# Strassen stages reworked: new signs of the operand sums, new weight granule layout, partial sums formed during loading, SBUF pools re-divided

A Trainium2 kernel in Tile, reviewed for correctness before it was run.

## The reference

~~~python
import math
import jax, jax.numpy as jnp
from jax import lax
import numpy as np
D_MODEL = 2048
BATCH = 1
SEQ = 512
DEPTH = 1
CONV_WIDTH = D_MODEL // 2
CONV_KERNEL = 31
POOL_WIDTH = D_MODEL // 2
POOL_WINDOWS = (2, 4, 8, 16)
N_POOL_GROUPS = len(POOL_WINDOWS)
POOL_GROUP = POOL_WIDTH // N_POOL_GROUPS
POOL_OUT_GROUP = D_MODEL // N_POOL_GROUPS
MAX_WINDOW = max(POOL_WINDOWS)
N_BRANCHES = 2
IN_COLS = 2 * CONV_WIDTH + POOL_WIDTH + N_BRANCHES * D_MODEL
FFN_HIDDEN = int(math.ceil(8 * D_MODEL / 3 / 256)) * 256
DEEPNORM_ALPHA = (2.0 * DEPTH) ** 0.25
DEEPNORM_BETA = (8.0 * DEPTH) ** -0.25
LN_EPS = 1e-5
kernel_name = "hybrid_conv_pool_gated_deepnorm"
def layer_norm(x, g, b):
    xf = x.astype(jnp.float32)
    mu = jnp.mean(xf, axis=-1, keepdims=True)
    xc = xf - mu
    var = jnp.mean(xc * xc, axis=-1, keepdims=True)
    y = xc * lax.rsqrt(var + LN_EPS) * g.astype(jnp.float32) + b.astype(jnp.float32)
    return y.astype(x.dtype)
def conformer_conv_branch(u_glu, dw_kernel, dw_bias, ln_g, ln_b, w_conv_out):
    a, gate = jnp.split(u_glu, 2, axis=-1)
    u = a * jax.nn.sigmoid(gate)
    u = lax.conv_general_dilated(
        u, dw_kernel[:, None, :].astype(u.dtype),
        window_strides=(1,), padding=[(CONV_KERNEL - 1, 0)],
        dimension_numbers=("NWC", "WIO", "NWC"),
        feature_group_count=CONV_WIDTH) + dw_bias
    u = layer_norm(u, ln_g, ln_b)
    u = jax.nn.silu(u)
    return jnp.einsum("bsc,cd->bsd", u, w_conv_out)
def multiscale_pool_branch(u, w_pool, pool_scale):
    B, S, _ = u.shape
    ug = u.reshape(B, S, N_POOL_GROUPS, POOL_GROUP).astype(jnp.float32)
    cs = jnp.cumsum(ug, axis=1)
    cs_pad = jnp.concatenate(
        [jnp.zeros((B, MAX_WINDOW, N_POOL_GROUPS, POOL_GROUP), jnp.float32), cs], axis=1)
    pos = jnp.arange(S, dtype=jnp.float32)[None, :, None]
    pooled = []
    for i, w in enumerate(POOL_WINDOWS):
        lagged = lax.dynamic_slice_in_dim(cs_pad[:, :, i], MAX_WINDOW - w, S, axis=1)
        count = jnp.minimum(pos + 1.0, float(w))
        mean = (cs[:, :, i] - lagged) / count
        pooled.append(mean - ug[:, :, i])
    pooled = jnp.stack(pooled, axis=2).astype(u.dtype)
    y = jnp.einsum("bsgc,gcd->bsgd", pooled, w_pool)
    return y.reshape(B, S, D_MODEL) * pool_scale
def setup_inputs(seed: int = 0) -> dict:
    key = jax.random.key(seed)
    ks = jax.random.split(key, 17)
    L, D = DEPTH, D_MODEL
    f32 = jnp.float32
    nrm = lambda k, shape, s: jax.random.normal(k, shape, f32) * s
    return {
        "x": jax.random.normal(ks[0], (BATCH, SEQ, D), f32),
        "w_in": nrm(ks[1], (L, D, IN_COLS), D ** -0.5),
        "dw_kernel": nrm(ks[2], (L, CONV_KERNEL, CONV_WIDTH), CONV_KERNEL ** -0.5),
        "dw_bias": nrm(ks[3], (L, CONV_WIDTH), 0.02),
        "conv_ln_g": 1.0 + nrm(ks[4], (L, CONV_WIDTH), 0.02),
        "conv_ln_b": nrm(ks[5], (L, CONV_WIDTH), 0.02),
        "w_conv_out": nrm(ks[6], (L, CONV_WIDTH, D), CONV_WIDTH ** -0.5),
        "w_pool": nrm(ks[7], (L, N_POOL_GROUPS, POOL_GROUP, POOL_OUT_GROUP), POOL_GROUP ** -0.5),
        "pool_scale": 1.0 + nrm(ks[8], (L, D), 0.02),
        "w_out": nrm(ks[9], (L, D, D), D ** -0.5 * DEEPNORM_BETA),
        "ln1_g": 1.0 + nrm(ks[10], (L, D), 0.02),
        "ln1_b": nrm(ks[11], (L, D), 0.02),
        "w_ffn_in": nrm(ks[12], (L, D, 2 * FFN_HIDDEN), D ** -0.5),
        "w_ffn_out": nrm(ks[13], (L, FFN_HIDDEN, D), FFN_HIDDEN ** -0.5 * DEEPNORM_BETA),
        "ln2_g": 1.0 + nrm(ks[14], (L, D), 0.02),
        "ln2_b": nrm(ks[15], (L, D), 0.02),
    }
def reference(x, w_in, dw_kernel, dw_bias, conv_ln_g, conv_ln_b, w_conv_out,
              w_pool, pool_scale, w_out, ln1_g, ln1_b, w_ffn_in, w_ffn_out,
              ln2_g, ln2_b):
    h = x
    c0 = 2 * CONV_WIDTH
    c1 = c0 + POOL_WIDTH
    for l in range(DEPTH):
        proj = jnp.einsum("bsd,de->bse", h, w_in[l])
        u_conv = proj[..., :c0]
        u_pool = proj[..., c0:c1]
        gates = jax.nn.sigmoid(proj[..., c1:])
        g_conv, g_pool = jnp.split(gates, N_BRANCHES, axis=-1)
        y_conv = conformer_conv_branch(u_conv, dw_kernel[l], dw_bias[l],
                                       conv_ln_g[l], conv_ln_b[l], w_conv_out[l])
        y_pool = multiscale_pool_branch(u_pool, w_pool[l], pool_scale[l])
        merged = g_conv * y_conv + g_pool * y_pool
        mix = jnp.einsum("bsd,de->bse", merged, w_out[l])
        h = layer_norm(DEEPNORM_ALPHA * h + mix, ln1_g[l], ln1_b[l])
        gu = jnp.einsum("bsd,df->bsf", h, w_ffn_in[l])
        g, up = jnp.split(gu, 2, axis=-1)
        f = jnp.einsum("bsf,fd->bsd", jax.nn.silu(g) * up, w_ffn_out[l])
        h = layer_norm(DEEPNORM_ALPHA * h + f, ln2_g[l], ln2_b[l])
    return h
_first_inputs = setup_inputs
def setup_inputs(seed=0):
    import zlib
    import numpy as np
    out = dict(_first_inputs(seed))
    spreads = {}
    factors = {'dw_bias': 8.0,
     'conv_ln_g': 8.0,
     'conv_ln_b': 8.0,
     'pool_scale': 8.0,
     'ln1_g': 2.75,
     'ln1_b': 2.788,
     'ln2_g': 2.782,
     'ln2_b': 2.75}
    for name, (base, spread) in spreads.items():
        noise = np.random.default_rng([zlib.crc32(name.encode()), seed]).standard_normal(out[name].shape)
        drawn = base * np.exp(spread * noise) if base else spread * noise
        out[name] = __import__('jax').numpy.asarray(drawn.astype(out[name].dtype))
    for name, factor in factors.items():
        out[name] = (out[name] * factor).astype(out[name].dtype)
    return out
_narrow_inputs = setup_inputs
def setup_inputs(seed=0):
    out = dict(_narrow_inputs(seed))
    wider = {'conv_ln_g': 4.59, 'conv_ln_b': 4.26, 'pool_scale': 3.69, 'ln2_g': 3.12, 'ln2_b': 3.13}
    for name, times in wider.items():
        mean = out[name].mean()
        out[name] = (mean + times * (out[name] - mean)).astype(out[name].dtype)
    return out
_drawn_inputs = setup_inputs
def setup_inputs(seed=0):
    import zlib
    import numpy as np
    out = dict(_drawn_inputs(seed))
    spreads = {}
    factors = {}
    for name, (base, spread) in spreads.items():
        noise = np.random.default_rng([zlib.crc32(name.encode()), seed]).standard_normal(out[name].shape)
        drawn = base * np.exp(spread * noise) if base else spread * noise
        out[name] = __import__('jax').numpy.asarray(drawn.astype(out[name].dtype))
    for name, factor in factors.items():
        out[name] = (out[name] * factor).astype(out[name].dtype)
    return out
~~~

## The kernel before

This version passed the check below.

~~~python
from contextlib import ExitStack
import numpy as np
import concourse.bass as bass
import concourse.tile as tile
from concourse import mybir
from concourse._compat import with_exitstack
from concourse.masks import make_identity
F32 = mybir.dt.float32
F32R = mybir.dt.float32r
I32 = mybir.dt.int32
AF = mybir.ActivationFunctionType
ALU = mybir.AluOpType
PSUM = bass.MemoryType.PSUM
DRAM = bass.MemoryType.DRAM
P = 128
D = 2048
S = 512
H = S // 2
CW = 1024
TAPS = 31
HID = 5632
WINDOWS = (2, 4, 8, 16)
ALPHA = 2.0 ** 0.25
EPS = 1e-5
KT = D // P
TB = S // P
NCH = D // 512
NSUB = HID // 256
FO_RUNS = (5, 5, 5, 5, 2)
EARLY = 3
PLAIN = 3
TAPS_AHEAD = 6
C_DW = 0
C_DWB = C_DW + 8 * TAPS
C_CG = C_DWB + 8
C_CB = C_CG + 8
C_PS = C_CB + 8
C_G1 = C_PS + 16
C_B1 = C_G1 + 16
C_RC = C_B1 + 16
C_END = C_RC + 4 * 16
@with_exitstack
def block_kernel(ctx, tc, xT, x, w1, wgs, wpool, wconv, wout, wfs, wfo, prm, rows, out):
    nc = tc.nc
    const = ctx.enter_context(tc.tile_pool(name="const", bufs=1))
    dp = ctx.enter_context(tc.tile_pool(name="pairs", bufs=46))
    up = ctx.enter_context(tc.tile_pool(name="units", bufs=10))
    small = ctx.enter_context(tc.tile_pool(name="small", bufs=3))
    dram = ctx.enter_context(tc.tile_pool(name="dram", bufs=1, space=DRAM))
    pp = ctx.enter_context(tc.tile_pool(name="ps", bufs=8, space=PSUM))
    def pair(dt=F32, shape=(2, 512)):
        return dp.tile([P, *shape], dt, tag="d", name="d")
    def unit(dt=F32, shape=(512,)):
        return up.tile([P, *shape], dt, tag="u", name="u")
    def bank():
        return pp.tile([P, 512], F32, tag="ps", name="ps")
    ident = const.tile([P, P], F32, name="ident")
    make_identity(nc, ident)
    pr = const.tile([P, C_END], F32, name="pr")
    def col(c):
        return pr[:, c:c + 1]
    def f32(t):
        return t.bitcast(F32)
    def split_into(hi, lo, src, engine=None):
        nc.scalar.copy(hi, src)
        (engine or nc.vector).tensor_tensor(lo, src, f32(hi), op=ALU.subtract)
    def split(src, engine=None):
        shape = src.shape[1:]
        hi, lo = pair(F32R, shape), pair(F32R, shape)
        split_into(hi, lo, src, engine)
        return hi, lo
    def halves(ts):
        return [t[:, i, :] for t in ts for i in range(2)]
    blocks = []
    def stretch(ap, *lead):
        at = len(blocks)
        blocks.extend(ap[lead + (g,)] for g in range(ap.shape[len(lead)]))
        return at
    use = {}
    for g in range(4):
        use["glu", g] = stretch(w1, g)
    for g in range(PLAIN):
        use["gate", g] = stretch(w1, 4 + g)
    strassen = []
    strassen_order = [8, 9] + list(range(PLAIN, 8))
    for i, g in enumerate(strassen_order):
        use["gate", g] = stretch(wgs, i)
    strassen.append(range(use["gate", strassen_order[0]], len(blocks)))
    for g in range(4):
        use["yc", g] = stretch(wconv, g)
        use["yp", g] = stretch(wpool, g)
    for c in range(2):
        use["out", c] = stretch(wout, c)
    for i in range(2):
        for c in (2, 3):
            use["out", c, i] = stretch(wout, c)
    for s in range(EARLY):
        use["fe", s] = len(blocks)
        blocks.extend(wfs[s, g, 0] for g in range(4))
    for s in range(NSUB):
        use["fs", s] = stretch(wfs, s)
    strassen.append(range(use["fs", 0], len(blocks)))
    g0 = 0
    for r, n in enumerate(FO_RUNS):
        for c in range(NCH):
            use["fo", r, c] = len(blocks)
            blocks.extend(wfo[c, g] for g in range(g0, g0 + n))
        g0 += n
    def in_strassen(n):
        return any(n in r for r in strassen)
    raw, ready = {}, {}
    AHEAD_DMA, AHEAD = 3, 2
    def load(n):
        if n < len(blocks) and n not in raw:
            src = blocks[n]
            if in_strassen(n):
                ts = [pair(shape=(2, 2, 256)) for _ in range(2)]
                for i in range(2):
                    nc.sync.dma_start(ts[i], src[i])
                raw[n] = ts
                return
            t = pair(shape=src.shape[1:])
            for k in (0, 1) if n == 0 else (slice(0, 2),):
                nc.sync.dma_start(t[:, k], src[:, k])
            raw[n] = t
    def prepare(n):
        if n >= len(blocks) or n in ready:
            return
        load(n)
        t = raw[n]
        raw[n] = None
        if in_strassen(n):
            ready[n] = combine(t, 0 <= n - use["fs", 0] < 4 * EARLY)
            return
        hi, lo = pair(F32R, t.shape[1:]), pair(F32R, t.shape[1:])
        for k in range(2) if n == 0 else (slice(0, 2),):
            split_into(hi[:, k], lo[:, k], t[:, k])
        ready[n] = hi, lo
    def combine(t, early):
        b1, b2 = t
        b11, b21, b12, b22 = b1[:, 0], b1[:, 1], b2[:, 0], b2[:, 1]
        t1, t4, t3, t2 = b11, b21, b12, unit(shape=(2, 256))
        sub = lambda o, p, q: nc.vector.tensor_tensor(o, p, q, op=ALU.subtract)
        if not early:
            h1, l1 = split(b1)
        sub(t1, b12, b11)
        sub(t3, b22, b12)
        sub(t2, b22, t1)
        sub(t4, b21, t2)
        h2, l2 = unit(F32R, (2, 256)), unit(F32R, (2, 256))
        split_into(h2, l2, t2)
        h3, l3 = split(b2)
        h4, l4 = split(b1)
        ops = {6: (h2, l2), 7: (h3[:, 0], l3[:, 0]), 3: (h3[:, 1], l3[:, 1]),
               5: (h4[:, 0], l4[:, 0]), 4: (h4[:, 1], l4[:, 1])}
        if not early:
            ops.update({1: (h1[:, 0], l1[:, 0]), 2: (h1[:, 1], l1[:, 1])})
        return ops
    background = []
    per_step = [TAPS_AHEAD]
    def weights(n):
        s = in_strassen(n)
        ahead = 1 if s or in_strassen(n + 1) else 4 if n >= use["fo", len(FO_RUNS) - 2, NCH - 1] else AHEAD
        for i in range(ahead + 1):
            prepare(n + i)
        for i in range(ahead + 1, ahead + 1 + (1 if s else AHEAD_DMA)):
            load(n + i)
            if in_strassen(n + i):
                break
        for _ in range(min(per_step[0], len(background))):
            background.pop(0)()
        return ready.pop(n)
    def flush():
        while background:
            background.pop(0)()
    def spread(items, n):
        return [items[i * len(items) // n:(i + 1) * len(items) // n] for i in range(n)]
    def channel_major(at, n_blocks, hi, lo, ps=None, half=None, during=()):
        ps = ps or [bank() for _ in range(4)]
        sl = slice(0, 512) if half is None else slice(H * half, H * half + H)
        during = spread(during, n_blocks)
        for g in range(n_blocks):
            for f in during[g]:
                f()
            wh, wl = weights(at + g)
            for k in range(2):
                kt = 2 * g + k
                for c in range(4):
                    cs = slice(c * P, (c + 1) * P)
                    first = g == 0 and k == 0
                    last = g == n_blocks - 1 and k == 1
                    o = ps[c][:, sl]
                    nc.tensor.matmul(o, lhsT=wh[:, k, cs], rhs=hi[kt], start=first, stop=False)
                    nc.tensor.matmul(o, lhsT=wh[:, k, cs], rhs=lo[kt], start=False, stop=False)
                    nc.tensor.matmul(o, lhsT=wl[:, k, cs], rhs=hi[kt], start=False, stop=last)
        return ps
    def position_major(at, n_blocks, hi, lo, tbs, during=()):
        ps = {t: bank() for t in tbs}
        during = spread(during, n_blocks)
        for g in range(n_blocks):
            for f in during[g]:
                f()
            wh, wl = weights(at + g)
            for k in range(2):
                kt = 2 * g + k
                for t in tbs:
                    ts = slice(t * P, (t + 1) * P)
                    first = g == 0 and k == 0
                    last = g == n_blocks - 1 and k == 1
                    nc.tensor.matmul(ps[t], lhsT=hi[kt][:, ts], rhs=wh[:, k, :], start=first, stop=False)
                    nc.tensor.matmul(ps[t], lhsT=hi[kt][:, ts], rhs=wl[:, k, :], start=False, stop=False)
                    nc.tensor.matmul(ps[t], lhsT=lo[kt][:, ts], rhs=wh[:, k, :], start=False, stop=last)
        return ps
    def mean_rstd(stats):
        mv = small.tile([P, 2], F32, name="mv")
        nc.vector.bn_aggr(mv, stats)
        v = small.tile([P, 1], F32, name="v")
        nc.vector.tensor_scalar(v, mv[:, 1:2], EPS, None, op0=ALU.add)
        i = small.tile([P, 1], I32, name="i")
        nc.vector.tensor_scalar(i, v.bitcast(I32), 1, None, op0=ALU.logical_shift_right)
        vs = small.tile([P, 3], F32, name="vs")
        for k, f in enumerate((64.0, 16.0, 4.0)):
            nc.vector.tensor_scalar(vs[:, k:k + 1], v, f, None, op0=ALU.mult)
        y = small.tile([P, 1], F32, name="y")
        nc.vector.tensor_scalar(y.bitcast(I32), i, -1.0, float(0x5F3759DF - (3 << 23) - (1 << 31)),
                                op0=ALU.mult, op1=ALU.add)
        for k in range(3):
            t = small.tile([P, 1], F32, name="t")
            nc.vector.scalar_tensor_tensor(t, y, vs[:, k:k + 1], y, op0=ALU.mult, op1=ALU.mult)
            y2 = small.tile([P, 1], F32, name="y")
            nc.vector.scalar_tensor_tensor(y2, t, -3.0, y, op0=ALU.add, op1=ALU.mult)
            y = y2
        return mv[:, 0:1], y
    xh, xl, x_raw = [], [], []
    def load_x(g):
        t = pair()
        for k in (0, 1) if g == 0 else (slice(0, 2),):
            nc.scalar.dma_start(t[:, k], xT[:, 2 * g:2 * g + 2][:, k])
        x_raw.append(t)
    def split_x(g):
        if g == 5:
            nc.scalar.dma_start(pr, prm)
        while len(x_raw) < min(KT // 2, g + 3):
            load_x(len(x_raw))
        h, l = pair(F32R), pair(F32R)
        for k in (0, 1) if g == 0 else (slice(0, 2),):
            if g == 0:
                nc.vector.tensor_copy(h[:, k], x_raw[g][:, k])
            else:
                nc.scalar.copy(h[:, k], x_raw[g][:, k])
            nc.vector.tensor_tensor(l[:, k], x_raw[g][:, k], f32(h[:, k]), op=ALU.subtract)
        xh.extend(halves([h]))
        xl.extend(halves([l]))
    def conv_taps(u, c):
        u, acc = u
        def first():
            nc.scalar.activation(acc, u, AF.Identity, scale=col(C_DW + c * TAPS + TAPS - 1), bias=col(C_DWB + c))
        def tap(s):
            nc.vector.scalar_tensor_tensor(acc[:, s:], u[:, :S - s], col(C_DW + c * TAPS + TAPS - 1 - s),
                                           acc[:, s:], op0=ALU.mult, op1=ALU.add)
        background.append(first)
        for s in range(1, TAPS):
            background.append(lambda s=s: tap(s))
    warm = small.tile([P, 1], F32, name="warm")
    nc.gpsimd.memset(warm, 0.0)
    nc.scalar.activation(warm, warm, AF.Sigmoid)
    load_x(0)
    load(0)
    load(1)
    conv = []
    for g in range(4):
        ps = channel_major(use["glu", g], 8, xh, xl, during=[lambda i=i: split_x(i) for i in range(8)] if g == 0 else ())
        u, acc = pair(), pair()
        for i in range(2):
            sg = unit()
            nc.scalar.activation(sg, ps[2 + i], AF.Sigmoid)
            nc.vector.tensor_tensor(u[:, i], ps[i], sg, op=ALU.mult)
            conv_taps((u[:, i], acc[:, i]), 2 * g + i)
        conv.extend(halves([acc]))
    gates = [[dram.tile([P, 2, 512], F32, name=f"gate{g}_{i}") for i in range(2)] for g in range(10)]
    acts = [dram.tile([P, 2, 512], F32, name=f"conv{i}") for i in range(4)]
    def take(t):
        r = pair()
        nc.sync.dma_start(r, t)
        return r
    pooled = {}
    def pool_pair(i):
        w = WINDOWS[i]
        state = []
        def start():
            u = take(gates[8 + i // 2][i % 2])
            state[:] = u, 1, u
        def double():
            s, q, u = state
            n = pair()
            nc.vector.tensor_tensor(n[:, :, q:], s[:, :, q:], s[:, :, :S - q], op=ALU.add)
            nc.vector.tensor_copy(n[:, :, :q], s[:, :, :q])
            state[:] = n, 2 * q, u
        def finish():
            s, _, u = state
            for k in range(2):
                nc.vector.tensor_tensor(s[:, k, :w - 1], s[:, k, :w - 1],
                                        pr[:, C_RC + 16 * i:C_RC + 16 * i + w - 1], op=ALU.mult)
            nc.vector.scalar_tensor_tensor(s, s, 1.0 / w, u, op0=ALU.mult, op1=ALU.subtract)
            pooled[i] = [halves([t]) for t in split(s)]
        return [start] + [double] * (w.bit_length() - 1) + [finish]
    normed = {}
    def norm_conv(t):
        ts = slice(t * P, (t + 1) * P)
        b2 = [bank(), bank()]
        st = small.tile([P, 2, 6], F32, name="cst")
        for h in range(2):
            for c in range(4):
                nc.tensor.transpose(b2[h][:, c * P:(c + 1) * P], conv[4 * h + c][:, ts], ident)
            nc.vector.bn_stats(st[:, h, :], b2[h])
        mu, rs = mean_rstd(st)
        nm = small.tile([P, 1], F32, name="nm")
        nc.vector.scalar_tensor_tensor(nm, mu, -1.0, rs, op0=ALU.mult, op1=ALU.mult)
        for h in range(2):
            if t % 2 == 0:
                normed[t // 2, h] = pair()
            nc.scalar.activation(normed[t // 2, h][:, t % 2], b2[h], AF.Identity, bias=nm, scale=rs)
    def swish(c):
        s = pair()
        for i in range(2):
            b = bank()
            ks = slice((2 * c + i) % 4 * P, (2 * c + i) % 4 * P + P)
            for t in range(TB):
                nc.tensor.transpose(b[:, t * P:(t + 1) * P], normed[t // 2, c // 2][:, t % 2, ks], ident)
            nc.scalar.activation(s[:, i], b, AF.Silu, bias=col(C_CB + 2 * c + i), scale=col(C_CG + 2 * c + i))
        nc.gpsimd.dma_start(acts[c], s)
    sums_x, raw_x = {}, {}
    def load_sum_x(i):
        if i not in raw_x:
            raw_x[i] = pair(), pair()
            for j, r in zip((i, i + 4), raw_x[i]):
                nc.scalar.dma_start(r, xT[:, 2 * j:2 * j + 2])
    def sum_x(i):
        load_sum_x(i)
        r1, r2 = raw_x.pop(i)
        a11, a21, a12, a22 = (r[:, :, H * h:H * h + H] for r in (r1, r2) for h in range(2))
        for o, a, b, op in ((a22, a21, a22, ALU.add), (a21, a11, a21, ALU.subtract),
                            (a11, a22, a11, ALU.subtract), (a12, a12, a11, ALU.subtract)):
            nc.vector.tensor_tensor(o, a, b, op=op)
        sums_x[i] = split(r1), split(r2)
    def operand_x(n, g, j):
        if n in (1, 2, 4):
            kt, at = 2 * g + j + (0 if n == 1 else 8), (H if n == 4 else 0)
            return (t[kt][:, at:at + H] for t in (xh, xl))
        r, at = {6: (0, 0), 7: (0, H), 3: (1, 0), 5: (1, H)}[n]
        return (t[:, j, at:at + H] for t in sums_x[g][r])
    def products(ns, w, g, ps, operand):
        for n in ns:
            wh, wl = w[n]
            for j in range(2):
                h, l = operand(n, g, j)
                for p in range(2):
                    cs = slice(p * P, (p + 1) * P)
                    o = ps[n][:, p * H:(p + 1) * H]
                    first, last = g == 0 and j == 0 and p == 0, g == 3 and j == 1 and p == 1
                    nc.tensor.matmul(o, lhsT=wh[:, j, cs], rhs=h, start=first, stop=False)
                    nc.tensor.matmul(o, lhsT=wh[:, j, cs], rhs=l, start=False, stop=False)
                    nc.tensor.matmul(o, lhsT=wl[:, j, cs], rhs=h, start=False, stop=last)
    def add(o, p, q):
        nc.vector.tensor_tensor(o, p, q, op=ALU.add)
    during = [()] * PLAIN
    during[PLAIN - 1] = [
        lambda: (flush(), norm_conv(0), norm_conv(1)),
        lambda: (norm_conv(2), norm_conv(3), load_sum_x(0)),
        lambda: (swish(0), swish(1), load_sum_x(1)), lambda: (swish(2), swish(3), sum_x(0)),
        lambda: (load_sum_x(2), sum_x(1)), lambda: (load_sum_x(3), sum_x(2)), lambda: sum_x(3), lambda: None]
    for g in range(PLAIN):
        pg = channel_major(use["gate", g], 8, xh, xl, during=during[g])
        for i in range(2):
            m = pair()
            for k in range(2):
                nc.scalar.activation(m[:, k], pg[2 * i + k], AF.Sigmoid)
            nc.gpsimd.dma_start(gates[g][i], m)
    taken = {}
    def strassen_gates(s, during=()):
        ns = (1, 2, 6, 7, 3, 5, 4)
        ps = {n: bank() for n in ns}
        during = spread(during, 4)
        for g in range(4):
            for f in during[g]:
                f()
            products(ns, weights(use["gate", s] + g), g, ps, operand_x)
        a, b, c11, c12 = (unit() for _ in range(4))
        nc.scalar.copy(a, ps[1])
        add(c11, ps[2], a)
        add(a, ps[6], a)
        add(b, ps[7], a)
        add(c12, ps[3], a)
        add(c12, ps[5], c12)
        add(a, ps[5], b)
        add(b, ps[4], b)
        for t, i, h in ((c11, 0, 0), (c12, 1, 0), (a, 1, 1), (b, 0, 1)):
            if s < 8:
                nc.scalar.activation(t, t, AF.Sigmoid)
            nc.gpsimd.dma_start(gates[s][i][:, :, h * H:h * H + H], t.rearrange("p (k s) -> p k s", k=2))
    def take_gate(g):
        taken["gate", g] = [take(gates[g][i]) for i in range(2)]
    ah, al = [], []
    def take_act_conv(c):
        taken["conv", c] = take(acts[c])
    def split_act_conv(c):
        h, l = split(taken["conv", c])
        ah.extend(halves([h]))
        al.extend(halves([l]))
    last = (lambda: None, lambda: take_act_conv(0), lambda: (split_act_conv(0), take_act_conv(1)),
            lambda: (split_act_conv(1), take_act_conv(2)))
    for s in strassen_order:
        strassen_gates(s, last if s == strassen_order[-1] else ())
    mh, ml = [], []
    for g in range(4):
        during = [lambda: take_gate(g), lambda: None, lambda: take_gate(4 + g), lambda: None]
        if g == 0:
            during[:2] = lambda: (split_act_conv(2), take_act_conv(3)), lambda: (split_act_conv(3), take_gate(g))
        pools = spread(pool_pair(g), 3) + [[]]
        during = [lambda d=d, fs=fs: [f() for f in [d] + fs] for d, fs in zip(during, pools)]
        pc = channel_major(use["yc", g], 4, ah, al, during=during)
        for c, m in enumerate(halves(taken["gate", g])):
            nc.vector.tensor_tensor(m, pc[c], m, op=ALU.mult)
        py = channel_major(use["yp", g], 1, *pooled[g])
        for c, m in enumerate(halves(taken["gate", 4 + g])):
            nc.vector.scalar_tensor_tensor(m, py[c], col(C_PS + 4 * g + c), m, op0=ALU.mult, op1=ALU.mult)
        for m, mc in zip(taken["gate", 4 + g], taken["gate", g]):
            nc.vector.tensor_tensor(m, m, mc, op=ALU.add)
            h, l = split(m)
            mh.extend(halves([h]))
            ml.extend(halves([l]))
    hp = {}
    kept = [[dram.tile([P, 2, 512], F32, name=f"kept{t}_{i}") for i in range(2)] for t in range(TB)]
    st1 = [const.tile([P, NCH, 6], F32, name=f"st1_{t}") for t in range(TB)]
    def load_residual(i):
        for t in range(TB):
            r = pair()
            nc.scalar.dma_start(r, x[t * P:(t + 1) * P, i * 1024:(i + 1) * 1024].rearrange("p (c n) -> p c n", c=2))
            hp[t, 2 * i], hp[t, 2 * i + 1] = halves([r])
            hp[t, "pair", i] = r
    def residual(t, c, ps):
        nc.vector.scalar_tensor_tensor(hp[t, c], hp[t, c], ALPHA, ps, op0=ALU.mult, op1=ALU.add)
        nc.vector.bn_stats(st1[t][:, c, :], hp[t, c])
    af, ahi, alo = {}, {}, {}
    def norm1(t):
        mr = []
        half, at = t // 2, t % 2 * P
        def stats():
            mr.extend(mean_rstd(st1[t]))
        def chunk(c):
            nc.vector.tensor_scalar(hp[t, c], hp[t, c], mr[0], mr[1], op0=ALU.subtract, op1=ALU.mult)
            b = bank()
            for k in range(4):
                ks = slice(k * P, (k + 1) * P)
                nc.tensor.transpose(b[:, ks], hp[t, c][:, ks], ident)
            parts = half == 0 or c > 1
            if t % 2 == 0:
                af[half, c] = pair(shape=(4, H))
                if parts:
                    ahi[half, c], alo[half, c] = pair(F32R, (4, H)), pair(F32R, (4, H))
            h4 = af[half, c][:, :, at:at + P]
            if c % 2:
                for k in range(4):
                    kt = 4 * c + k
                    nc.scalar.activation(h4[:, k], b[:, k * P:(k + 1) * P], AF.Identity,
                                         bias=col(C_B1 + kt), scale=col(C_G1 + kt))
            else:
                g, beta = (pr[:, a + 4 * c:a + 4 * c + 4].unsqueeze(2).broadcast_to([P, 4, P]) for a in (C_G1, C_B1))
                nc.vector.tensor_tensor(h4, b.rearrange("p (k s) -> p k s", k=4), g, op=ALU.mult)
                nc.vector.tensor_tensor(h4, h4, beta, op=ALU.add)
            if parts:
                hi, lo = (a[half, c][:, :, at:at + P] for a in (ahi, alo))
                nc.scalar.copy(hi, h4)
                nc.gpsimd.tensor_tensor(lo, h4, f32(hi), op=ALU.subtract)
            if c % 2:
                nc.gpsimd.dma_start(kept[t][c // 2], hp[t, "pair", c // 2])
        return [stats] + [lambda c=c: chunk(c) for c in range(NCH)]
    load_residual(0)
    for c in range(2):
        ps = position_major(use["out", c], 8, mh, ml, range(TB))
        if c == 0:
            load_residual(1)
        for t in range(TB):
            residual(t, c, ps[t])
    for i in range(2):
        for c in (2, 3):
            ps = position_major(use["out", c, i], 8, mh, ml, (2 * i, 2 * i + 1), during=norm1(c - 2) if i else ())
            for t in (2 * i, 2 * i + 1):
                residual(t, c, ps[t])
    spilled = [dram.tile([P, 2, 512], F32, name=f"act{s}") for s in range(NSUB)]
    sums = {}
    def sum_s(i):
        a11, a12, a21, a22 = (0, i), (0, i + 2), (1, i), (1, i + 2)
        def step(n, o, a, b, op):
            nc.vector.tensor_tensor(af[o], af[a], af[b], op=op)
            sums[n, i] = split(af[o], nc.gpsimd)
        return [lambda: step(1, a22, a21, a22, ALU.add), lambda: step(3, a21, a11, a21, ALU.subtract),
                lambda: step(2, a11, a22, a11, ALU.subtract), lambda: step(4, a12, a12, a11, ALU.subtract)]
    def operand(n, g, j):
        i, k = (2 * g + j) // 4, (2 * g + j) % 4
        if n in (1, 2, 4):
            half, shift = {1: (0, 0), 2: (0, 2), 4: (1, 2)}[n]
            h, l = ahi[half, i + shift], alo[half, i + shift]
        else:
            h, l = sums[{3: 4, 5: 1, 6: 2, 7: 3}[n], i]
        return h[:, k], l[:, k]
    def gate1(ps, a, c11):
        nc.scalar.copy(a, ps[1])
        add(c11, ps[2], a)
        nc.scalar.activation(c11, c11, AF.Silu)
    early = {}
    def first_products(s, during):
        ps = {n: bank() for n in (1, 2)}
        during = spread(during, 4)
        for g in range(4):
            for f in during[g]:
                f()
            h, l = weights(use["fe", s] + g)
            products((1, 2), {1: (h[:, 0], l[:, 0]), 2: (h[:, 1], l[:, 1])}, g, ps, operand)
        early[s] = pair()
        gate1(ps, early[s][:, 0], early[s][:, 1])
    def strassen_ffn(s, during=()):
        ns = (6, 7, 3, 5, 4) if s < EARLY else (1, 2, 6, 7, 3, 5, 4)
        ps = {n: bank() for n in ns}
        during = spread(during, 4)
        for g in range(4):
            for f in during[g]:
                f()
            products(ns, weights(use["fs", s] + g), g, ps, operand)
        b, c12 = unit(), unit()
        if s < EARLY:
            a, c11 = early[s][:, 0], early[s][:, 1]
        else:
            a, c11 = unit(), unit()
            gate1(ps, a, c11)
        add(a, ps[6], a)
        add(b, ps[7], a)
        add(c12, ps[3], a)
        add(c12, ps[5], c12)
        nc.vector.tensor_tensor(c11, c11, c12, op=ALU.mult)
        add(a, ps[5], b)
        add(b, ps[4], b)
        nc.scalar.activation(b, b, AF.Silu)
        nc.vector.tensor_tensor(b, b, a, op=ALU.mult)
        for i, t in enumerate((c11, b)):
            nc.gpsimd.dma_start(spilled[s][:, :, i * H:(i + 1) * H], t.rearrange("p (k s) -> p k s", k=2))
    for s, fs in enumerate(spread(norm1(2) + norm1(3) + sum_s(0) + sum_s(1), EARLY)):
        first_products(s, fs)
    act = {}
    def take_act(s):
        if s in act or s >= NSUB:
            return
        t = pair()
        nc.sync.dma_start(t, spilled[s])
        act[s] = t
    def split_act(s):
        take_act(s)
        h, l = split(act[s])
        act[s] = halves([h]), halves([l])
    for s in range(NSUB):
        strassen_ffn(s, (lambda: None, lambda: None, lambda: take_act(0), lambda: split_act(0)) if s == NSUB - 1 else ())
    st2 = [const.tile([P, NCH, 6], F32, name=f"st2_{t}") for t in range(TB)]
    def row(i, c):
        t = pair()
        for k in range(2):
            nc.sync.dma_start(t[:, k], rows[i, 2 * c + k].broadcast_to([P, 512]))
        return t
    g1, b1 = {}, {}
    def restore(t, i):
        if i not in g1:
            g1[i], b1[i] = row(0, i), row(1, i)
        r = pair()
        nc.sync.dma_start(r, kept[t][i])
        nc.vector.tensor_tensor(r, r, g1[i], op=ALU.mult)
        nc.vector.tensor_tensor(r, r, b1[i], op=ALU.add)
        h = hp[t, "pair", i]
        nc.vector.scalar_tensor_tensor(h, r, ALPHA, h, op0=ALU.mult, op1=ALU.add)
    def accumulate(r, t, c, ps):
        if r == 0:
            if c % 2 == 0:
                hp[t, "pair", c // 2] = pair()
                hp[t, c], hp[t, c + 1] = halves([hp[t, "pair", c // 2]])
            nc.scalar.copy(hp[t, c], ps)
        else:
            nc.vector.tensor_tensor(hp[t, c], hp[t, c], ps, op=ALU.add)
        if r == len(FO_RUNS) - 1:
            nc.vector.bn_stats(st2[t][:, c, :], hp[t, c])
    def norm2(t):
        mr = []
        def stats():
            mu, rs = mean_rstd(st2[t])
            nm = small.tile([P, 1], F32, name="nm")
            if t == TB - 1:
                nc.vector.tensor_scalar(nm, mu, -1.0, None, op0=ALU.mult)
            else:
                nc.vector.scalar_tensor_tensor(nm, mu, -1.0, rs, op0=ALU.mult, op1=ALU.mult)
            mr.extend((mu, rs, nm))
        def chunk(c):
            mu, rs, nm = mr
            z = hp[t, c]
            g, b = g2[c // 2][:, c % 2], b2[c // 2][:, c % 2]
            if t == TB - 1 or t == TB - 2 and c > 1:
                if t == TB - 1 and c > 1:
                    nc.scalar.activation(z, z, AF.Identity, bias=nm)
                    nc.gpsimd.tensor_tensor(z, z, g, op=ALU.mult)
                else:
                    nc.vector.scalar_tensor_tensor(z, z, mu, g, op0=ALU.subtract, op1=ALU.mult)
                nc.vector.scalar_tensor_tensor(z, z, rs, b, op0=ALU.mult, op1=ALU.add)
            else:
                nc.scalar.activation(z, z, AF.Identity, bias=nm, scale=rs)
                nc.gpsimd.tensor_tensor(z, z, g, op=ALU.mult)
                nc.gpsimd.tensor_tensor(z, z, b, op=ALU.add)
            (nc.scalar if c % 2 else nc.sync).dma_start(out[t * P:(t + 1) * P, c * 512:(c + 1) * 512], z)
        return [stats] + [lambda c=c: chunk(c) for c in range(NCH)]
    g0 = 0
    for r, n in enumerate(FO_RUNS[:-1]):
        for c in range(NCH):
            during = []
            if c == 0 and r == 0:
                during = [lambda s=s: split_act(s) for s in range(1, n)]
            elif c >= NCH - 2:
                nxt = range(g0 + n, g0 + n + FO_RUNS[r + 1])
                m = len(nxt) // 2
                during = [lambda s=s: split_act(s) for s in (nxt[m:] if c == NCH - 1 else nxt[:m])]
            elif r in (1, 2):
                during = [lambda t=t, c=c: restore(t, r - 1) for t in (2 * c, 2 * c + 1)]
            ps = {t: bank() for t in range(TB)}
            steps = spread(during, n)
            for g in range(n):
                for f in steps[g]:
                    f()
                wh, wl = weights(use["fo", r, c] + g)
                hi, lo = act[g0 + g]
                for k in range(2):
                    for t in range(TB):
                        ts = slice(t * P, (t + 1) * P)
                        first, last = g == 0 and k == 0, g == n - 1 and k == 1
                        nc.tensor.matmul(ps[t], lhsT=hi[k][:, ts], rhs=wh[:, k, :], start=first, stop=False)
                        nc.tensor.matmul(ps[t], lhsT=hi[k][:, ts], rhs=wl[:, k, :], start=False, stop=False)
                        nc.tensor.matmul(ps[t], lhsT=lo[k][:, ts], rhs=wh[:, k, :], start=False, stop=last)
            for t in range(TB):
                accumulate(r, t, c, ps[t])
        g0 += n
        if r == len(FO_RUNS) - 3:
            g2, b2 = ([row(i, k) for k in range(2)] for i in (2, 3))
    r = len(FO_RUNS) - 1
    w = {}
    due = [()] * NCH
    for t in range(TB):
        ts = slice(t * P, (t + 1) * P)
        for c in range(NCH):
            b = bank()
            for g in range(FO_RUNS[r]):
                if (c, g) not in w:
                    w[c, g] = weights(use["fo", r, c] + g)
                wh, wl = w[c, g]
                hi, lo = act[g0 + g]
                for k in range(2):
                    first, last = g == 0 and k == 0, g == FO_RUNS[r] - 1 and k == 1
                    nc.tensor.matmul(b, lhsT=hi[k][:, ts], rhs=wh[:, k], start=first, stop=False)
                    nc.tensor.matmul(b, lhsT=hi[k][:, ts], rhs=wl[:, k], start=False, stop=False)
                    nc.tensor.matmul(b, lhsT=lo[k][:, ts], rhs=wh[:, k], start=False, stop=last)
            accumulate(r, t, c, b)
            for f in due[c]:
                f()
        due = spread(norm2(t), NCH)
    for fs in due:
        for f in fs:
            f()
def _granules(w, cols):
    k = w.shape[0]
    w = w.reshape(k // 256, 2, P, w.shape[1])
    return np.stack([w[..., c].transpose(0, 2, 1, 3) for c in cols])
def _strassen_granules(w):
    w = w.reshape(2, 4, 2, P, *w.shape[1:])
    return w.transpose(5, 1, 4, 3, 0, 2, 6)
def _by_tile(v):
    return v.reshape(-1, P).T
def kernel(x, w_in, dw_kernel, dw_bias, conv_ln_g, conv_ln_b, w_conv_out, w_pool, pool_scale, w_out,
           ln1_g, ln1_b, w_ffn_in, w_ffn_out, ln2_g, ln2_b):
    import concourse.bacc as bacc
    from concourse.bass_utils import run_bass_kernel_spmd
    x2 = np.asarray(x)[0]
    r = lambda at, n: np.arange(at, at + n)
    runs = lambda at, n: [r(at + 512 * i, 512) for i in range(n)]
    pairs = lambda at, n, shift: [np.concatenate((r(at + 256 * i, 256), r(at + shift + 256 * i, 256))) for i in range(n)]
    gate_runs = runs(3 * CW, 8)
    prm = np.zeros((P, C_END), np.float32)
    prm[:, C_DW:C_DWB] = np.asarray(dw_kernel)[0].T.reshape(8, P, TAPS).transpose(1, 0, 2).reshape(P, 8 * TAPS)
    for at, v in ((C_DWB, dw_bias), (C_CG, conv_ln_g), (C_CB, conv_ln_b), (C_PS, pool_scale),
                  (C_G1, ln1_g), (C_B1, ln1_b)):
        v = _by_tile(np.asarray(v)[0])
        prm[:, at:at + v.shape[1]] = v
    for i, w in enumerate(WINDOWS):
        prm[:, C_RC + 16 * i:C_RC + 16 * i + w - 1] = w / np.arange(1, w, dtype=np.float32)
    arrays = {
        "xT": x2.T.reshape(KT, P, S).transpose(1, 0, 2),
        "x": x2,
        "w1": _granules(np.asarray(w_in)[0], pairs(0, 4, CW) + gate_runs[:PLAIN]),
        "wgs": np.concatenate([_strassen_granules(np.asarray(w_in)[0][:, c].reshape(D, 2, 1, 256)) for c in runs(2 * CW, 2) + gate_runs[PLAIN:]]),
        "wpool": np.stack([_granules(w, runs(0, 1))[0] for w in np.asarray(w_pool)[0]]),
        "wconv": _granules(np.asarray(w_conv_out)[0], runs(0, 4)),
        "wout": _granules(np.asarray(w_out)[0], runs(0, 4)),
        "wfs": _strassen_granules(np.asarray(w_ffn_in)[0].reshape(D, 2, NSUB, 256)),
        "wfo": _granules(np.asarray(w_ffn_out)[0], runs(0, 4)),
        "prm": prm,
        "rows": np.stack([np.asarray(v)[0] for v in (ln1_g, ln1_b, ln2_g, ln2_b)]).reshape(4, NCH, 1, 512),
    }
    arrays = {n: np.ascontiguousarray(a) for n, a in arrays.items()}
    nc = bacc.Bacc("TRN2", target_bir_lowering=False, num_devices=1)
    args = {n: nc.dram_tensor(n, a.shape, mybir.dt.from_np(a.dtype), kind="ExternalInput").ap()
            for n, a in arrays.items()}
    out = nc.dram_tensor("out", (S, D), F32, kind="ExternalOutput").ap()
    with tile.TileContext(nc) as tc:
        block_kernel(tc, out=out, **args)
    r = run_bass_kernel_spmd(nc, [arrays], core_ids=[0])
    return r.results[0]["out"].reshape(1, S, D)
~~~

## The change

The change switches the Strassen-Winograd products to a sign variant whose weight-side operands are pure sums. Two of those sums can then be formed while the weights load, by a plain load followed by an accumulating load from the GpSimd queue, and VectorE is left with two adds per block. The host packs each granule as w12, w22, w21, w11, so the three raw blocks and the two sums are contiguous or evenly strided. Raw blocks move to a new three-block pool, and pairs and units shrink to pay for it.

~~~diff
--- before.py
+++ after.py
@@ -42,17 +42,20 @@
 @with_exitstack
 def block_kernel(ctx, tc, xT, x, w1, wgs, wpool, wconv, wout, wfs, wfo, prm, rows, out):
     nc = tc.nc
     const = ctx.enter_context(tc.tile_pool(name="const", bufs=1))
-    dp = ctx.enter_context(tc.tile_pool(name="pairs", bufs=46))
-    up = ctx.enter_context(tc.tile_pool(name="units", bufs=10))
+    dp = ctx.enter_context(tc.tile_pool(name="pairs", bufs=40))
+    tp = ctx.enter_context(tc.tile_pool(name="triples", bufs=6))
+    up = ctx.enter_context(tc.tile_pool(name="units", bufs=4))
     small = ctx.enter_context(tc.tile_pool(name="small", bufs=3))
     dram = ctx.enter_context(tc.tile_pool(name="dram", bufs=1, space=DRAM))
     pp = ctx.enter_context(tc.tile_pool(name="ps", bufs=8, space=PSUM))
     def pair(dt=F32, shape=(2, 512)):
         return dp.tile([P, *shape], dt, tag="d", name="d")
     def unit(dt=F32, shape=(512,)):
         return up.tile([P, *shape], dt, tag="u", name="u")
+    def triple(dt=F32):
+        return tp.tile([P, 3, 2, 256], dt, tag="w3", name="w3")
     def bank():
         return pp.tile([P, 512], F32, tag="ps", name="ps")
     ident = const.tile([P, P], F32, name="ident")
     make_identity(nc, ident)
@@ -95,9 +98,9 @@
         for c in (2, 3):
             use["out", c, i] = stretch(wout, c)
     for s in range(EARLY):
         use["fe", s] = len(blocks)
-        blocks.extend(wfs[s, g, 0] for g in range(4))
+        blocks.extend(wfs[s, g, :, 2:4] for g in range(4))
     for s in range(NSUB):
         use["fs", s] = stretch(wfs, s)
     strassen.append(range(use["fs", 0], len(blocks)))
     g0 = 0
@@ -113,12 +116,13 @@
     def load(n):
         if n < len(blocks) and n not in raw:
             src = blocks[n]
             if in_strassen(n):
-                ts = [pair(shape=(2, 2, 256)) for _ in range(2)]
-                for i in range(2):
-                    nc.sync.dma_start(ts[i], src[i])
-                raw[n] = ts
+                w3, t31 = triple(), pair(shape=(2, 2, 256))
+                nc.sync.dma_start(t31, src[:, 1::2])
+                nc.gpsimd.dma_start(t31, src[:, 0:1].broadcast_to([P, 2, 2, 256]), accum_op=ALU.add)
+                nc.sync.dma_start(w3, src[:, 1:])
+                raw[n] = w3, t31
                 return
             t = pair(shape=src.shape[1:])
             for k in (0, 1) if n == 0 else (slice(0, 2),):
                 nc.sync.dma_start(t[:, k], src[:, k])
@@ -135,27 +139,25 @@
         hi, lo = pair(F32R, t.shape[1:]), pair(F32R, t.shape[1:])
         for k in range(2) if n == 0 else (slice(0, 2),):
             split_into(hi[:, k], lo[:, k], t[:, k])
         ready[n] = hi, lo
+    def add(o, p, q):
+        nc.vector.tensor_tensor(o, p, q, op=ALU.add)
+    def sub(o, p, q):
+        nc.vector.tensor_tensor(o, p, q, op=ALU.subtract)
     def combine(t, early):
-        b1, b2 = t
-        b11, b21, b12, b22 = b1[:, 0], b1[:, 1], b2[:, 0], b2[:, 1]
-        t1, t4, t3, t2 = b11, b21, b12, unit(shape=(2, 256))
-        sub = lambda o, p, q: nc.vector.tensor_tensor(o, p, q, op=ALU.subtract)
-        if not early:
-            h1, l1 = split(b1)
-        sub(t1, b12, b11)
-        sub(t3, b22, b12)
-        sub(t2, b22, t1)
-        sub(t4, b21, t2)
-        h2, l2 = unit(F32R, (2, 256)), unit(F32R, (2, 256))
-        split_into(h2, l2, t2)
-        h3, l3 = split(b2)
-        h4, l4 = split(b1)
-        ops = {6: (h2, l2), 7: (h3[:, 0], l3[:, 0]), 3: (h3[:, 1], l3[:, 1]),
-               5: (h4[:, 0], l4[:, 0]), 4: (h4[:, 1], l4[:, 1])}
-        if not early:
-            ops.update({1: (h1[:, 0], l1[:, 0]), 2: (h1[:, 1], l1[:, 1])})
+        w3, t31 = t
+        w22, w21 = w3[:, 0], w3[:, 1]
+        t24 = pair(shape=(2, 2, 256))
+        add(t24[:, 0], t31[:, 1], w22)
+        add(t24[:, 1], t24[:, 0], w21)
+        h2, l2 = split(t24)
+        h1, l1 = split(t31)
+        h3, l3 = triple(F32R), triple(F32R)
+        n3 = 1 if early else 3
+        split_into(h3[:, :n3], l3[:, :n3], w3[:, :n3])
+        ops = {6: (h2[:, 0], l2[:, 0]), 4: (h2[:, 1], l2[:, 1]), 7: (h1[:, 0], l1[:, 0]), 5: (h1[:, 1], l1[:, 1])}
+        ops.update({n: (h3[:, i], l3[:, i]) for i, n in enumerate((3, 2, 1)[:n3])})
         return ops
     background = []
     per_step = [TAPS_AHEAD]
     def weights(n):
@@ -338,10 +340,10 @@
     def sum_x(i):
         load_sum_x(i)
         r1, r2 = raw_x.pop(i)
         a11, a21, a12, a22 = (r[:, :, H * h:H * h + H] for r in (r1, r2) for h in range(2))
-        for o, a, b, op in ((a22, a21, a22, ALU.add), (a21, a11, a21, ALU.subtract),
-                            (a11, a22, a11, ALU.subtract), (a12, a12, a11, ALU.subtract)):
+        for o, a, b, op in ((a22, a21, a22, ALU.subtract), (a21, a21, a11, ALU.subtract),
+                            (a11, a11, a22, ALU.subtract), (a12, a12, a11, ALU.subtract)):
             nc.vector.tensor_tensor(o, a, b, op=op)
         sums_x[i] = split(r1), split(r2)
     def operand_x(n, g, j):
         if n in (1, 2, 4):
@@ -360,10 +362,8 @@
                     first, last = g == 0 and j == 0 and p == 0, g == 3 and j == 1 and p == 1
                     nc.tensor.matmul(o, lhsT=wh[:, j, cs], rhs=h, start=first, stop=False)
                     nc.tensor.matmul(o, lhsT=wh[:, j, cs], rhs=l, start=False, stop=False)
                     nc.tensor.matmul(o, lhsT=wl[:, j, cs], rhs=h, start=False, stop=last)
-    def add(o, p, q):
-        nc.vector.tensor_tensor(o, p, q, op=ALU.add)
     during = [()] * PLAIN
     during[PLAIN - 1] = [
         lambda: (flush(), norm_conv(0), norm_conv(1)),
         lambda: (norm_conv(2), norm_conv(3), load_sum_x(0)),
@@ -387,14 +387,14 @@
             products(ns, weights(use["gate", s] + g), g, ps, operand_x)
         a, b, c11, c12 = (unit() for _ in range(4))
         nc.scalar.copy(a, ps[1])
         add(c11, ps[2], a)
-        add(a, ps[6], a)
+        sub(a, ps[6], a)
         add(b, ps[7], a)
         add(c12, ps[3], a)
         add(c12, ps[5], c12)
         add(a, ps[5], b)
-        add(b, ps[4], b)
+        sub(b, ps[4], b)
         for t, i, h in ((c11, 0, 0), (c12, 1, 0), (a, 1, 1), (b, 0, 1)):
             if s < 8:
                 nc.scalar.activation(t, t, AF.Sigmoid)
             nc.gpsimd.dma_start(gates[s][i][:, :, h * H:h * H + H], t.rearrange("p (k s) -> p k s", k=2))
@@ -493,10 +493,10 @@
         a11, a12, a21, a22 = (0, i), (0, i + 2), (1, i), (1, i + 2)
         def step(n, o, a, b, op):
             nc.vector.tensor_tensor(af[o], af[a], af[b], op=op)
             sums[n, i] = split(af[o], nc.gpsimd)
-        return [lambda: step(1, a22, a21, a22, ALU.add), lambda: step(3, a21, a11, a21, ALU.subtract),
-                lambda: step(2, a11, a22, a11, ALU.subtract), lambda: step(4, a12, a12, a11, ALU.subtract)]
+        return [lambda: step(1, a22, a21, a22, ALU.subtract), lambda: step(3, a21, a21, a11, ALU.subtract),
+                lambda: step(2, a11, a11, a22, ALU.subtract), lambda: step(4, a12, a12, a11, ALU.subtract)]
     def operand(n, g, j):
         i, k = (2 * g + j) // 4, (2 * g + j) % 4
         if n in (1, 2, 4):
             half, shift = {1: (0, 0), 2: (0, 2), 4: (1, 2)}[n]
@@ -515,9 +515,9 @@
         for g in range(4):
             for f in during[g]:
                 f()
             h, l = weights(use["fe", s] + g)
-            products((1, 2), {1: (h[:, 0], l[:, 0]), 2: (h[:, 1], l[:, 1])}, g, ps, operand)
+            products((1, 2), {1: (h[:, 1], l[:, 1]), 2: (h[:, 0], l[:, 0])}, g, ps, operand)
         early[s] = pair()
         gate1(ps, early[s][:, 0], early[s][:, 1])
     def strassen_ffn(s, during=()):
         ns = (6, 7, 3, 5, 4) if s < EARLY else (1, 2, 6, 7, 3, 5, 4)
@@ -532,15 +532,15 @@
             a, c11 = early[s][:, 0], early[s][:, 1]
         else:
             a, c11 = unit(), unit()
             gate1(ps, a, c11)
-        add(a, ps[6], a)
+        sub(a, ps[6], a)
         add(b, ps[7], a)
         add(c12, ps[3], a)
         add(c12, ps[5], c12)
         nc.vector.tensor_tensor(c11, c11, c12, op=ALU.mult)
         add(a, ps[5], b)
-        add(b, ps[4], b)
+        sub(b, ps[4], b)
         nc.scalar.activation(b, b, AF.Silu)
         nc.vector.tensor_tensor(b, b, a, op=ALU.mult)
         for i, t in enumerate((c11, b)):
             nc.gpsimd.dma_start(spilled[s][:, :, i * H:(i + 1) * H], t.rearrange("p (k s) -> p k s", k=2))
@@ -671,10 +671,10 @@
     k = w.shape[0]
     w = w.reshape(k // 256, 2, P, w.shape[1])
     return np.stack([w[..., c].transpose(0, 2, 1, 3) for c in cols])
 def _strassen_granules(w):
-    w = w.reshape(2, 4, 2, P, *w.shape[1:])
-    return w.transpose(5, 1, 4, 3, 0, 2, 6)
+    w = w.reshape(2, 4, 2, P, *w.shape[1:]).transpose(5, 1, 3, 0, 4, 2, 6)
+    return np.stack([w[:, :, :, k, c] for k, c in ((0, 1), (1, 1), (1, 0), (0, 0))], axis=3)
 def _by_tile(v):
     return v.reshape(-1, P).T
 def kernel(x, w_in, dw_kernel, dw_bias, conv_ln_g, conv_ln_b, w_conv_out, w_pool, pool_scale, w_out,
            ln1_g, ln1_b, w_ffn_in, w_ffn_out, ln2_g, ln2_b):
~~~

## The check

The check is the build for the chip, then a run in the instruction-level simulator with its race detector on. The run must end, and the outputs must be finite and agree with the reference within bounds. The ways it can end:

A. it passes
B. a data race: two accesses to the same memory (SBUF, PSUM or DRAM) that nothing orders, a PSUM bank conflict among them
C. a semaphore race: a wait that different increments can meet, or an increment or clear that is not ordered with a wait and can change what the wait sees
D. deadlock or hang: instructions wait on each other for ever, whether the build finds the cycle, the simulator stops, or the run times out
E. NaN or inf turns up in an output or on the way
F. wrong values: finite, but they differ from the reference by more than the check allows
G. a read of memory that was never written or still holds another tile's data, or an access out of bounds
H. the build refuses the kernel: no space, an operand or instruction that the hardware rules do not allow, or a check of the builder such as low-precision accumulation
I. the chip stops the program with an error

## The review, before the run

**Algebra.** The host stacks `((0, 1), (1, 1), (1, 0), (0, 0))`, giving w12, w22, w21, w11. `src[:, 1::2]` is (w22, w11). Adding the broadcast w12 makes `t31` = (w12+w22, w11+w12). `t24` is then (w11+w12+w22, the sum of all four).

Activation sums:
- S1 = a21−a22, S3 = a21−a11
- S2 = a11−a21+a22, S4 = a12−S2

Outputs:
- P6−P1+P7 = a22(w11+w12+w22) − a21·w11.
- Adding P5 leaves a21·w12 + a22·w22 = c22.
- `sub(b, ps[4], b)` leaves a21·w11 + a22·w21 = c21.
- P6−P1+P5+P3 = a11·w12 + a12·w22 = c12.

Both `sum_x` and `sum_s` read a11 for S3 before overwriting it. The `operand` maps still fit. Cancellation is of the same order as before.

**Indices.** `w3 = src[:, 1:]` is (w22, w21, w11), which matches products (3, 2, 1). The early blocks `wfs[s, g, :, 2:4]` are (w21, w11), and `first_products` swaps its indices to match. With `n3 = 1`, the unwritten parts of `h3` and `l3` are never read, because early `ns` omits products 1 and 2.

**Accumulating load.** The sync DMA writes `t31`, and the gpsimd DMA then reads and rewrites it. They share a tile, so the write-after-write dependency makes the second wait for the first's completion. The reads in `add(t24[:, 0], t31[:, 1], w22)` and `split(t31)` wait for the gpsimd DMA. The Trainium skill (DMA: Bandwidth & Descriptors) requires accumulation to be issued from GpSimd and each destination element to be named once. Both hold, and a source may repeat. The patterns fold to three dims and the dtype is fp32 throughout.

**Space.** Before: 46·4 + 10·2 = 204 KiB per partition. After: 40·4 + 6·6 + 4·2 = 204 KiB. Nothing else grew.

**Units, 4 slots.** `combine` no longer uses any. `strassen_gates` and late `strassen_ffn` need exactly a, b, c11, c12. The next group waits for the gpsimd stores, which need no new unit.

**Triples, 6 slots.** Block n holds h3 and l3. Block n+1 holds w3, h3 and l3. That is 5. Once w3 of n+1 is split, w3 of n+2 takes its place, so the count stays 5.

**Pairs, 40 slots: the least trusted place.**
- Strassen gates: xh/xl 16, sums_x 16, block n 4, and for n+1 `t31`, h2, l2, h1, l1. Writing l1 makes 41 in code order. The products of block n need none of the blocked tiles: their operands and banks depend on earlier work only. They can run first and free four slots, so this is a stall rather than a cycle.
- Entry from the last plain gate: 32 + 4 (two prepared blocks) + 5 = 41 at l1. The prepared block's matmuls accumulate into existing banks and free two.
- Second half of `out`: mh/ml 16, hp 6 or 7, `norm1(0)` 12, weights up to 9, so about 43 in code order. Prepared blocks can run their matmuls. The first block of the last chunk is prepared before `chunk(3)`, and its matmuls also free a merged pair. Bank order does not block it, because `chunk(3)`'s transposes need no new pair.
- FFN Strassen: operands 28, early 3, block n 4, block n+1 4, plus one `t31` = 40, exactly full. Later groups, from `s = EARLY` on, peak at 37.
- Pool and conv merge: about 35.
- Output projection: run 0 peaks near 31. Run 3's last chunk with `ahead` 4 is 8+10+2+4+13 = 37. The last run is about 33.

**PSUM.** Still seven banks of eight per group. Bank use, start flags and the evacuation pattern are unchanged.

**Races on DRAM tiles.** `gates`, `spilled` and `kept` are handled as before.

The remaining doubts are the 40-slot pool, which relies on prepared matmuls going ahead of a blocked split, and whether the builder accepts the accumulating broadcast load.

A 82%, B 3%, C 1%, D 6%, E 1%, F 2%, G 1%, H 4%, I 0%.

Forecast: A.

## The result

The version passed the check. It also gave the right result on a Trainium2 chip.

## An earlier try

An earlier version of this change was refused by the build:

~~~text
ValueError: Not enough space for pool "units" with 10 kb per partition, max_allocated=0 in MemoryType.SB. There was 9.09375 kb per partition left
  Pool allocated at kernel.py:48
  line 715, in kernel: block_kernel(tc, out=out, **args)
~~~

From that version to this one:

~~~diff
--- before.py
+++ after.py
@@ -45,7 +45,7 @@
     const = ctx.enter_context(tc.tile_pool(name="const", bufs=1))
     dp = ctx.enter_context(tc.tile_pool(name="pairs", bufs=40))
     tp = ctx.enter_context(tc.tile_pool(name="triples", bufs=6))
-    up = ctx.enter_context(tc.tile_pool(name="units", bufs=5))
+    up = ctx.enter_context(tc.tile_pool(name="units", bufs=4))
     small = ctx.enter_context(tc.tile_pool(name="small", bufs=3))
     dram = ctx.enter_context(tc.tile_pool(name="dram", bufs=1, space=DRAM))
     pp = ctx.enter_context(tc.tile_pool(name="ps", bufs=8, space=PSUM))
~~~

## Which parts matter

Each of these was run through the same check:

- the change without its part at lines 99 to 120 (from `blocks.extend(wfs[s, g, 0] for g in range(4))`) of the kernel before: was refused by the build ("AssertionError: in_.size() = 2048, out.size() = 131072 in_.shape = (4, 2, 256), out.shape = (128, 2, 2, 256) /   line 372, in block_kernel: pg = channel_major(use["gate", g], 8, xh, xl, during=during[g]) /   line 186, in channel_major: wh, wl = weights(at + g)")

## Why

**Values.** The new sign variant is consistent at every place it touches. `((0, 1), (1, 1), (1, 0), (0, 0))` packs w12, w22, w21, w11, so `t31` becomes (w12+w22, w11+w12). `t24` becomes w11+w12+w22, then the sum of all four blocks.

The activation side gives a21−a22, a21−a11, a11−a21+a22 and a12 minus the last. P6−P1+P7 is then a22(w11+w12+w22) − a21·w11. `add(a, ps[5], b)` turns this into c22, and `sub(b, ps[4], b)` leaves a21·w11 + a22·w21, which is c21. Keeping the old `add` on product 4 would have left finite wrong values (not run).

In both sum routines, a21−a11 is formed before a11 is overwritten.

**Early products.** The blocks are `wfs[s, g, :, 2:4]`, that is (w21, w11), and `{1: (h[:, 1], l[:, 1]), 2: (h[:, 0], l[:, 0])}` follows that order. The former indices would have paired a11 with w21 (not run). With `n3 = 1` only product 3 is taken from `h3`, and the early `ns` asks for neither 1 nor 2.

**Layout and load.** The run with one part left out shows that these two belong together. The new granule is (P, 4, 2, 256), so the old `src[i]` picks one partition. The build refused it with `in_.shape = (4, 2, 256), out.shape = (128, 2, 2, 256)`.

**Accumulating DMA.** The sync load and the gpsimd accumulate both write `t31`. This is a write-after-write on one tracked tile, so Tile puts a wait between them, and VectorE's and ScalarE's reads wait on the accumulate. The destination names each element once; only the source repeats. With the two lines in the opposite order, the accumulate would have read a tile not yet written, and the plain load would then have replaced the sum, so w12 would have been lost (not run).

**Space.** The earlier try had five units: 160 + 36 + 10 = 206 KiB. The build stopped at `units`, with 9.09375 kb left against 10. Four units need 8, and the total is 204 KiB, the same as the version that passed before.

Four are enough because `combine` no longer takes units. A gate group and a late FFN group each take `a`, `b`, `c11` and `c12`; the FFN groups with `s < EARLY` take two. Three would stop a late FFN group: `c12` needs a slot while `a`, `b` and `c11` each still have a use that must wait for `c12` to be written (not run).

**Pair slots.** In the gate groups 32 operand tiles, 4 for block n and 5 for block n+1 make 41 against 40. In code order the split of n+1 that needs the last slot stands before the products of n, which hold four.

Those products depend only on tiles and banks prepared earlier, so they may be scheduled ahead of the blocked split, and their slots come back. The build and the run ended, which fits this reading.

**Not settled.** No run shows the real peak of the pair pool, how many fewer slots would still work, or whether that stall occurs. The left-out run tests the shape of the load, not the order of the two DMAs.

## On a chip

The version also gave the right result on a Trainium2 chip, so little is left open on correctness. The DMA page of the Trainium skill says nothing holds the destination bytes between an accumulating DMA's read and its write, so the order rests on the wait that Tile places on the first load, and one right run does not try every timing. Speed is not shown.

## The review in hindsight

The forecast was right. Two steps decided it. The first expanded the products symbolically through to c12, c21 and c22, with the host packing order carried into `combine` and `first_products`. The second noticed that the slot for the 41st pair tile in the gate groups is freed by products which depend on earlier work only, and so called it a stall and not a cycle.

The space line, 204 KiB on both sides, matches what the earlier try shows: one more unit was refused.

The weaker part is bookkeeping. "Pool and conv merge: about 35" is given without a sum, and the last gate group, where `take_act_conv` and `split_act_conv` add pairs while gate operands are live, is not counted. That place is safe: the last group's products at g = 0 release eight operand tiles before `take_act_conv(0)` appears in code order.

The 6% on D was fair for a pool counted above its size.

## What to carry to other kernels

When a host-side layout changes, trace every index that reads it, on every path; here the old load on the new layout was refused by the build. When pools are re-divided, add the bytes over all pools and count the tiles of one tag that must be live together: one extra 2 KiB unit slot was refused. An accumulating DMA needs a completion wait on the load it adds to, and each destination element named once; the queue gives no order.
